# A change to a kernel

A Trainium2 kernel in raw Bass. Each change is traced through the code before it is run; then its result is given, and at the end why.

## The inputs

From the reference program:

~~~python
D_MODEL = 1024
BATCH = 1
SEQ = 256
DEPTH = 2
GRID_W = 64
CTX_LEN = 256
HEAD_DIM = 64
N_SLOTS = D_MODEL // HEAD_DIM
CONV_CH = D_MODEL // 2
CONV_W = 3
NA_HEADS = N_SLOTS // 2
NA_ROWS = 8
NA_COLS = 16
SWA_HEADS = N_SLOTS // 2
SWA_KV_HEADS = max(1, SWA_HEADS // 4)
SWA_WINDOW = 128
BLOCK = 128
DIFF_HEADS = N_SLOTS // 4
D_FF = 256 * math.ceil(8 * D_MODEL / 3 / 256)
N_EXPERTS = 8
TOP_K = 2
D_FF_EXPERT = D_FF // 2
ROPE_THETA = 10000.0
EPS = 1e-6
NEG = -1e30
N_EVEN = (DEPTH + 1) // 2
N_ODD = DEPTH // 2
NA_W = NA_HEADS * HEAD_DIM
EV_Q = 3 * CONV_CH + NA_W
EV_KV = 2 * NA_W
EV_OUT = CONV_CH + NA_W
C_Q = SWA_HEADS * HEAD_DIM
C_KV = SWA_KV_HEADS * HEAD_DIM
D_QK = DIFF_HEADS * 2 * HEAD_DIM
D_V = DIFF_HEADS * 2 * HEAD_DIM
OD_Q = C_Q + D_QK
OD_KV = 2 * C_KV + D_QK + D_V
OD_OUT = C_Q + D_V
DEPTH_2 = 1
A_HEAD_DIM = 64
A_HEADS_PER_GROUP = 4
A_GROUPS = ((128, 1), (512, 4), (2048, 16))
A_HEADS = A_HEADS_PER_GROUP * len(A_GROUPS)
B_HEADS = 8
B_NOPE = 64
def setup_inputs(seed=0):
    out = dict(first_inputs(seed))
    for name, value in second_inputs(seed + 1).items():
        if name != "x":
            out[name + "_2"] = value
    return out
def setup_inputs(seed=0):
    import zlib
    import numpy as np
    out = dict(_drawn_inputs(seed))
    spreads = {}
    factors = {'ev_q_g': 8.0,
     'ev_k_g': 8.0,
     'ev_rpb': 8.0,
     'od_cq_g': 8.0,
     'od_ck_g': 8.0,
     'od_sink': 8.0,
     'od_dq_g': 8.0,
     'od_dk_g': 5.448,
     'od_lam_q1': 3.032,
     'od_lam_k2': 5.406,
     'b_gate_2': 8.0,
     'mla_q_norm_2': 3.251,
     'od_subln_g': 3.112}
    for name, (base, spread) in spreads.items():
        noise = np.random.default_rng([zlib.crc32(name.encode()), seed]).standard_normal(out[name].shape)
        drawn = base * np.exp(spread * noise) if base else spread * noise
        out[name] = jnp.asarray(drawn.astype(out[name].dtype))
    for name, factor in factors.items():
        out[name] = (out[name] * factor).astype(out[name].dtype)
    return out
~~~

## The kernel

This version passes the check below. Parts that the changes do not touch are left out, as marked.

~~~python
import math
from contextlib import ExitStack
import numpy as np
import concourse.bass as bass
from concourse import mybir
F32 = mybir.dt.float32
R32 = mybir.dt.float32r
U32 = mybir.dt.uint32
I32 = mybir.dt.int32
ALU = mybir.AluOpType
ACT = mybir.ActivationFunctionType
AX = mybir.AxisListType
D = 1024
NEG = -1e30
EPS = 1e-6
LAM_INIT = 0.8 - 0.6 * math.exp(-0.3 * 1)
KT = D // 128
(IDN, SEL, ROPC, ROPS, RAC, RAS, RMC, RMS, COLM, IOT, REV, NCORE) = (
# ... lines 19 to 25 stand in the diff
    "ev_w_in": (1, 1024, 3072), "ev_conv_w": (1, 3, 512), "ev_q_g": (1, 64), "ev_k_g": (1, 64),
    "ev_rpb": (1, 8, 15, 31), "ev_w_out": (1, 1024, 1024), "ffn_w1": (1, 1024, 2816),
    "ffn_w3": (1, 1024, 2816), "ffn_w2": (1, 2816, 1024), "od_w_in": (1, 1024, 2304),
    "od_cq_g": (1, 64), "od_ck_g": (1, 64), "od_sink": (1, 8), "od_dq_g": (1, 64),
# ... lines 30 to 36 left out
    "norm_mlp_pre_2": (1024,), "w_ff1_2": (1024, 4096), "w_ff2_2": (4096, 1024),
    "norm_mlp_post_2": (1024,),
}
def constants():
# ... lines 41 to 48 stand in the diff
    ang = (pos[:, :, None] * inv).astype(f).reshape(256, 32)
    inva = (f(500000.0) ** (-(np.arange(8, dtype=f) * f(2.0) / f(16)))).astype(f)
    anga = (t.astype(f)[:, None] * inva).astype(f)
    invm = (f(10000.0) ** (-(np.arange(16, dtype=f) * f(2.0) / f(32)))).astype(f)
# ... lines 53 to 56 left out
            c[:, base_c + i * w:base_c + (i + 1) * w] = np.cos(a[i * 128:(i + 1) * 128])
            c[:, base_s + i * w:base_s + (i + 1) * w] = np.sin(a[i * 128:(i + 1) * 128])
    col = np.arange(64)
    c0 = np.clip(col - 8, 0, 48)
# ... lines 61 to 67 stand in the diff
    masks = [dist <= 128]
    for dil in (1, 4, 16):
        masks.append((dist % dil == 0) & (dist // dil <= 64))
    for n, m in enumerate(masks):
        m = np.where(m, 0.0, NEG).astype(f)
        for i in range(2):
            at = SWAM + n * 512 + i * 256
            c[:, at:at + 256] = m[i * 128:(i + 1) * 128]
# ... lines 76 to 79 left out
class Tok:
    def __init__(self, eng):
        self.eng, self.used, self.sem, self.val = eng, False, None, None
class Queue:
# ... lines 84 to 86 left out
    def __call__(self, fn, *waits, dma=None):
        t = Tok(self.name)
        self.cur.append((self.wanted(waits), fn, t, dma))
# ... lines 90 to 92 left out
    def wanted(self, waits):
        ws, todo = [], list(waits)
# ... lines 95 to 102 left out
    def mark(self):
        m = []
        self.cur.append(m)
        return m
# ... lines 107 to 119 left out
    def number(self, sem):
        n = 0
        for _, _, t, dma in walk(self.items):
            if t.used and dma is None:
                n += 1
                t.sem, t.val = sem, n
    def emit(self, eng, flag, items=None, seen=None):
        seen = {} if seen is None else seen
        for x in self.items if items is None else items:
# ... lines 129 to 131 left out
            if isinstance(x, Branch):
                steps = {}
                for _, _, t, dma in walk(x.items):
                    sm, v, by = (dma[0], dma[1], 16) if dma else (t.sem, t.val, 1)
# ... lines 136 to 138 left out
                for w in x.waits:
                    eng.wait_ge(w.sem, w.val)
# ... lines 141 to 149 left out
            ws, fn, t, dma = x
            for w in ws:
                if w.eng == self.name == "pe":
                    continue
                if seen.get(id(w.sem), 0) < w.val:
                    eng.wait_ge(w.sem, w.val)
                    seen[id(w.sem)] = w.val
            ins = fn(eng)
            if t.used and dma is None:
                ins.then_inc(t.sem, 1)
class Branch:
    def __init__(self, waits):
        self.items, self.waits = [], waits
# ... lines 163 to 168 left out
class Slot:
    def __init__(self, ap, sem=None):
        self.ap, self.sem, self.n, self._free, self.held = ap, sem, 0, [], False
    @property
    def free(self):
        return self._free
    @free.setter
    def free(self, toks):
        self._free, self.held = toks, False
class Ring:
    def __init__(self, slots):
        self.slots, self.at = slots, 0
    def take(self, hold=True):
        s = self.slots[self.at % len(self.slots)]
        self.at += 1
        assert not (hold and s.held)
        s.held = hold
        return s
def build(nc, I, cst_d, scr_d, out_d, stage):
    ctx = ExitStack()
    with ctx:
        _build(nc, ctx, I, cst_d, scr_d, out_d, stage)
def _build(nc, ctx, I, cst_d, scr_d, out_d, stage):
    def sb(name, cols, dt=F32):
        return ctx.enter_context(nc.sbuf_tensor(name, [128, cols], dt))
    def sem(name):
        return ctx.enter_context(nc.semaphore(name))
    pe, act, dve, pool, sp = (Queue(n) for n in ("pe", "act", "dve", "pool", "sp"))
    engines = {"pe": pe, "act": act, "dve": dve, "pool": pool, "sp": sp}
    def dma(q, out, in_, s, count, *waits):
        q(lambda e: e.dma_start(out, in_).then_inc(s, 16), *waits, dma=(s, count))
        d = Tok("dma")
        d.sem, d.val = s, count
        return d
# ... lines 203 to 205 left out
    def finish(flag=None):
        while open_phases:
            open_phases[-1].close()
        return _finish(nc, ctx, engines, h_t, hready, out_d, s_out, dma, sem, flag)
    cst = sb("cst", NCORE)
# ... lines 211 to 230 stand in the diff
    s_vec = sem("s_vec")
    s_h = sem("s_h")
    s_scr = sem("s_scr")
    s_bias = sem("s_bias")
    s_out = sem("s_out")
    s_l1 = sem("s_l1")
    s_b2 = sem("s_b2")
    class Phase:
        count = 0
        def __init__(self):
# ... lines 241 to 243 left out
            self.name = f"ph{Phase.count}_"
            self.n = 0
        def __call__(self, cols, dt=F32, parts=128):
            self.n += 1
            return self.stack.enter_context(nc.sbuf_tensor(f"{self.name}{self.n}", [parts, cols], dt))[:, :]
        def pair(self, cols):
            return self(cols, R32), self(cols, R32)
        def slots(self, n, cols, dt=F32):
            return Ring([Slot(self(cols, dt)) for _ in range(n)])
# ... lines 253 to 287 stand in the diff
        d = dve(lambda e: e.tensor_tensor(lo, src, hi.bitcast(F32), ALU.subtract), a, *waits)
        return [a, d]
    def sub(x, *idx):
        return tuple(y[idx] for y in x)
# ... lines 292 to 296 left out
    def mm(out, lhsT, rhs, start, stop, *waits):
        return pe(lambda e: e.matmul(out, lhsT, rhs, start=start, stop=stop), *waits)
    def tr(out, in_, *waits):
        p = in_.shape[0]
        return pe(lambda e: e.transpose(out, in_, cst[0:p, IDN:IDN + p]), *waits)
    def tt(q, out, a, b, op, *waits):
        return q(lambda e: e.tensor_tensor(out, a, b, op), *waits)
# ... lines 304 to 309 left out
    def af(out, in_, func, *waits, bias=None, scale=None, accum=None):
# ... lines 311 to 318 left out
    def copy(q, out, in_, *waits):
        if q is act:
            return af(out, in_, ACT.Copy, *waits)
        return q(lambda e: e.tensor_copy(out, in_), *waits)
# ... lines 323 to 335 left out
    rows = {}
    at = 0
    vec_loads = []
    for name, src, n in (
        ("c", I["c"][0], 8), ("cc", I["c_ctx"], 8), ("n1a", I["norm1_g"][0], 8), ("n1b", I["norm1_g"][1], 8),
        ("n2a", I["norm2_g"][0], 8), ("n2b", I["norm2_g"][1], 8), ("mixpre", I["norm_mix_pre_2"], 8),
        ("mlppre", I["norm_mlp_pre_2"], 8), ("conv", I["ev_conv_w"][0].rearrange("a b -> (a b)"), 12),
        ("qn", I["mla_q_norm_2"], 4), ("kvn", I["mla_kv_norm_2"], 2), ("sub", I["od_subln_g"][0], 1),
    ):
        rows[name] = at
        vec_loads.append((vr1[at:at + n, :], src.rearrange("(a b) -> a b", b=128)))
        at += n
    for name in ("ev_q_g", "ev_k_g"):
        rows[name] = at
        for j in range(2):
            vec_loads.append((vr1[at:at + 1, 64 * j:64 * j + 64], I[name]))
        at += 1
    vec_loads.append((vr2[0:96, :], I["ada_b"].rearrange("l (a b) -> (l a) b", b=128)))
    load(act, cst[:, :], cst_d[:, 0:NCORE], s_small, c_small)
    for n, (o, i_) in enumerate(vec_loads):
        c_vec[0] += 16
        t_vec = dma(act, o, i_, s_vec, c_vec[0], z_vr)
    t_cst = load(act, SM[0:1, 0:1], cst_d[0:1, 0:1], s_small, c_small)
    xs_d = [I["x"][0, 0:128, :], I["x"][0, 128:256, :], I["ctx"][0, 0:128, :], I["ctx"][0, 128:256, :]]
# ... lines 360 to 438 stand in the diff
        t = ts(dve, ss, ss, 1.0 / w, ALU.mult, EPS, ALU.add, *waits)
        return tt(pool, ss, ss, EXPO[:, 0:1].broadcast_to([128, n]) if n > 1 else EXPO[:, 0:1], ALU.pow, t, z_e)
    def norm_T(tiles, ready, xs, tmps, group, out, col0, *waits):
        toks = []
        for t in range(2):
            ss = SS[:, t:t + 1]
            x = xs.take()
            a = af(x.ap, tiles[t], ACT.Square, ready[t], *waits, x.free, ssf[t], accum=ss)
            r = rstd(ss, 1, D, a)
# ... lines 448 to 452 left out
        for k0 in range(0, KT, 2):
# ... lines 454 to 460 left out
            for k in range(k0, k0 + 2):
# ... lines 462 to 465 left out
                else:
                    fr.append(ts(dve, o_, i_, sc(k), ALU.mult, sh(k), ALU.add, p, gt, tm.free, *waits))
            b.free = [fr[-1]]
            e = parts(v3(tm.ap, 2), sub(out, slice(None), slice(k0, k0 + 2), slice(col0, col0 + 256)), fr, *waits)
# ... lines 470 to 479 left out
    def head_norm(src, nh, hd, dst, ready, ss, sq, *waits):
        w = nh * hd
        a = af(sq[:, 0:w], src, ACT.Square, ready, *waits)
# ... lines 483 to 485 left out
        t2 = tt(dve, dst.rearrange("p (h d) -> p h d", d=hd), src.rearrange("p (h d) -> p h d", d=hd),
                ss[:, 0:nh].rearrange("p (h o) -> p h o", o=1).broadcast_to([128, nh, hd]), ALU.mult, r, *waits)
        return t2
    def attention(units, P, PT, after, filler=()):
# ... lines 490 to 493 left out
        def scores(u):
            u["P"] = []
            for i, (qs, keys) in enumerate(u["qk"]):
                b = ring5.take()
                at = 0
# ... lines 499 to 505 left out
                at = 0
# ... lines 507 to 558 left out
    def residual(dst, ps, g, tmp, *waits):
        t = tt(dve, tmp, ps, g, ALU.mult, *waits)
        t2 = tt(pool, dst, dst, tmp, ALU.add, t, *waits)
        return t, t2
    def proj(x, nt, K, src, n, ready, banks, last=True):
        bs = [banks.take() for _ in range(nt)]
        kc = 2048 // n
        for k0 in range(0, K, kc):
            m = min(kc, K - k0)
            w, tw, s = wload(src[k0 * 128:(k0 + m) * 128, :], m, n)
# ... lines 569 to 577 left out
    def feat(x, src, f0, m, ntok, ready, banks):
        w, tw, s = wload(src[:, f0 * 128:(f0 + m) * 128], KT, m * 128)
        per = 512 // ntok
        res = []
        for j in range(m):
            if j % per == 0:
                b = banks.take()
            o = (j % per) * ntok
            for k in range(KT):
                p = mm3(b.ap[:, o:o + ntok], sub(w, slice(None), k, slice(j * 128, (j + 1) * 128)),
                        sub(x, slice(None), k, slice(0, ntok)), k == 0, k == KT - 1, tw, ready, b.free)
            if j % per == per - 1 or j == m - 1:
                res.append((b, p))
        s.free = [p]
        return res
    hready = [t_h] * 4
    def out_proj(w_src, yT, yready, nt, gate, gtok, tmps, tmpfree):
        ends = [None] * nt
        for half in range(2):
            for t, (b, p) in enumerate(proj(yT, nt, KT, w_src[:, half * 512:half * 512 + 512], 512, yready, ring6)):
                tm = tmps[(half * nt + t) % len(tmps)]
                g = gate[:, (t // 2) * D + half * 512:(t // 2) * D + half * 512 + 512]
                t1, t2 = residual(h_t[t][:, half * 512:half * 512 + 512], b.ap[:, :], g, tm.ap, p, gtok, tm.free,
                                  tmpfree, hready[t])
                b.free = [t1]
                tm.free = [t2]
# ... lines 604 to 615 stand in the diff
    L0 = Phase()
    QT, KTT, V = L0(2048), L0(2048), L0(2048)
    YC = v3(L0.pair(2048), 4)
    BREV = (L0(2048), L0(2048))
    LA = Phase()
    AT4 = v3(LA.pair(4096), KT)
    XS = LA.slots(2, 1024)
    TM = LA.slots(3, 512)
# ... lines 624 to 626 left out
    dep = [r_sh1["t"], r_sc1["t"]]
    g0 = mod_group("n1a", sh1, sc1, 0, dep)
    g1 = mod_group("n1a", sh1, sc1, 1, dep)
    a_ready = norm_T(h_t[0:2], hready[0:2], XS, TM, g0, AT4, 0, fz) + \
        norm_T(h_t[2:4], hready[2:4], XS, TM, g1, AT4, 256, fz)
    z_rp = pool(lambda e: e.memset(RP, 0.0), fz)
    t_rp = dma(pool, RP[0:120, 48:79], I["ev_rpb"][0].rearrange("h r c -> (h r) c"), s_scr, 16, z_rp)
    t_sc = dma(pool, scr_d[:, :], RP[0:120, :], s_scr, 32, t_rp)
    nb = 0
    for i in range(2):
        for rr in range(2):
            for h in range(8):
                src = bass.AP(tensor=scr_d.tensor, offset=(h * 15 + 7 - 2 * i - rr) * 128,
# ... lines 640 to 654 left out
    for which in range(3):
        res = proj(AT4, 4, KT, I["ev_w_in"][0, :, 1536 + which * 512:2048 + which * 512], 512, a_ready, ring8)
        for t, (b, p) in enumerate(res):
# ... lines 658 to 671 left out
            dst = (QT3, KT3)[which][:, :, t * 128:(t + 1) * 128]
            src = b2.ap[:, :].rearrange("p (c t) -> p c t", c=4)
# ... lines 674 to 681 left out
    for jj in range(2):
        ps = [feat(AT4, I["ev_w_in"][0, :, c0:c0 + 512], 2 * jj, 2, 512, a_ready, ring8) for c0 in (512, 1024, 0)]
        for j in (2 * jj, 2 * jj + 1):
# ... lines 685 to 693 left out
            e3 = ts(dve, cv3, CU3[:, :, 0:256], VT[:, rows["conv"] + j:rows["conv"] + j + 1], ALU.mult, None, None,
                    e2, t_vt, cvfree[j % 3])
            e4 = stt(cv3, CU3[:, :, 1:257], VT[:, rows["conv"] + 4 + j:rows["conv"] + 5 + j], cv3, ALU.mult, ALU.add, e3)
            e5 = stt(cv3, CU3[:, :, 2:258], VT[:, rows["conv"] + 8 + j:rows["conv"] + 9 + j], cv3, ALU.mult, ALU.add, e4)
# ... lines 698 to 700 left out
            e7 = parts(CV, sub(YC, slice(None), j), e6)
# ... lines 702 to 704 left out
    LA.close()
    LB = Phase()
    YNT = v3(LB.pair(2048), 4)
    P = [LB(512) for _ in range(4)]
# ... lines 709 to 717 stand in the diff
    y_ready = []
    def finish_tile(bank, den, tok, nh, hd, yslot, dstT, at, *waits):
        rd = dve(lambda e: e.reciprocal(den, den), tok, *waits)
        e = tt(dve, yslot.ap[:, 0:nh * hd].rearrange("p (h d) -> p h d", d=hd),
               bank.ap[:, 0:nh * hd].rearrange("p (h d) -> p h d", d=hd),
               den.rearrange("p (h o) -> p h o", o=1).broadcast_to([128, nh, hd]), ALU.mult, rd, yslot.free, *waits)
        bank.free = [e]
        return to_T(yslot, e, nh * hd // 128, dstT, at, *waits)
    def to_T(yslot, e, nchunk, dst, at, *waits):
        b = ring5.take()
        for c in range(nchunk):
            t = tr(b.ap[:, c * 128:(c + 1) * 128], yslot.ap[:, c * 128:(c + 1) * 128], e, b.free)
        yslot.free = [t]
        src = b.ap[:, 0:nchunk * 128].rearrange("p (c t) -> p c t", c=nchunk)
        r = parts(src, sub(dst, slice(None), slice(0, nchunk), slice(at, at + 128)), t, *waits)
        b.free = r
        return r
    for t in range(4):
        ob = oring.take(False)
        ofree = list(ob.free)
        for h in range(8):
# ... lines 739 to 752 left out
            units.append(dict(skew=True, qk=[(q, keys)], v=v, o=ob.ap[:, h * 64:(h + 1) * 64], neg=[NEGM[:, n_:n_ + 1]],
                              den=[DEN[:, n_:n_ + 1]], pre=[qk_done, t_bm], done=done,
                              ofree=(lambda ob=ob, h=h: ob.free if h == 0 else None)))
    attention(units, P, PTb, f1, fill)
    f2 = fence()
    out_proj(I["ev_w_out"][0], [sub(YC, slice(None), k) for k in range(4)] + [sub(YNT, slice(None), k) for k in range(4)],
             [conv_done, y_ready], 4, GBC, [r_g1["t"]], TMPS, f2)
# ... lines 760 to 768 stand in the diff
    L0.close()
    LF = Phase()
    AT4 = v3(LF.pair(4096), KT)
    LX = Phase()
    XS, TM = LX.slots(2, 1024), LX.slots(3, 512)
    gr = [mod_group("n2a", sh2, sc2, v, dep) for v in range(2)]
    a_ready = norm_T(h_t[0:2], hready[0:2], XS, TM, gr[0], AT4, 0, f3) + \
        norm_T(h_t[2:4], hready[2:4], XS, TM, gr[1], AT4, 256, f3)
    f4 = fence()
    LX.close()
    HID = v3(LF.pair(11 * 512), 11)
# ... lines 780 to 791 stand in the diff
                r1[j][0].free = [e1]
                e2 = tt(dve, th.ap, sl.ap, r3[j][0].ap[:, :], ALU.mult, e1, r3[j][1], th.free, f4)
                r3[j][0].free = [e2]
                sl.free = [e2]
                e3 = parts(th.ap, sub(HID, slice(None), f0_ + j), e2, hfree)
                th.free = e3
                hid_ready[f0_ + j] = e3
# ... lines 799 to 805 stand in the diff
                                  GBC[:, (t // 2) * D + half * 512:(t // 2) * D + half * 512 + 512],
                                  tm.ap, p, r_g2["t"], tm.free, hready[t], f4)
                b.free = [t1]
                tm.free = [t2]
# ... lines 810 to 837 stand in the diff
    MSK = A3(512)
    GAIN = A3(256)
    LV = A3(256)
    SNK = A3(8)
    c_l1 = [0]
    for i, nm in enumerate(("od_cq_g", "od_ck_g", "od_dq_g", "od_dk_g")):
        c_l1[0] += 16
        dma(act, GAIN[:, i * 64:(i + 1) * 64], I[nm].broadcast_to([128, 64]), s_l1, c_l1[0], f5)
    for i, nm in enumerate(("od_lam_q1", "od_lam_k1", "od_lam_q2", "od_lam_k2")):
        c_l1[0] += 16
        dma(act, LV[:, i * 64:(i + 1) * 64], I[nm].broadcast_to([128, 64]), s_l1, c_l1[0], f5)
# ... lines 849 to 851 left out
    dma(act, SUBG, I["od_subln_g"].broadcast_to([128, 128]), s_l1, c_l1[0] - 16, f5)
    dma(act, SNK, I["od_sink"].broadcast_to([128, 8]), s_l1, c_l1[0], f5)
    c_l1[0] += 16
    t_l1 = dma(act, MSK, cst_d[:, SWAM:SWAM + 512], s_l1, c_l1[0], f5)
# ... lines 856 to 882 left out
    AT4 = v3(A3.pair(4096), KT)
    LX = Phase()
    XS, TM = LX.slots(2, 1024), LX.slots(3, 512)
    dep = [r_sh1["t"], r_sc1["t"]]
    gr = [mod_group("n1b", sh1, sc1, v, dep) for v in range(2)]
    a_ready = norm_T(h_t[0:2], hready[0:2], XS, TM, gr[0], AT4, 0, f5) + \
# ... lines 889 to 894 left out
    XN = Ring([Slot(A3(512)) for _ in range(2)])
    XR = Ring([Slot(A3(512)) for _ in range(3)])
    XT = Ring([Slot(A3(512)) for _ in range(2)])
# ... lines 898 to 900 left out
    def rope(x, g, i, nh, dst, tmp, ready, *waits):
# ... lines 902 to 904 left out
        a = tt(dve, dst.rearrange("p (h f) -> p h f", h=nh), x.rearrange("p (h f) -> p h f", h=nh), tc, ALU.mult,
               ready, t_tab, *waits)
        for r_ in range(2):
            tsv = TS5[:, g, i, :, r_, :].rearrange("p (o q) f -> p o q f", o=1).broadcast_to([128, nh, 2, 16])
            b = tt(pool, t4[:, :, :, r_, :], x4[:, :, :, 1 - r_, :], tsv, ALU.mult, ready, t_tab, *waits)
        return tt(dve, dst, dst, tmp, ALU.add, a, b)
    def qkv_unit(b, at, w, g, t, p, dst3, dup):
# ... lines 912 to 914 left out
        ss.free = sq.free = [n_]
# ... lines 916 to 922 left out
        xn.free = [r]
# ... lines 924 to 930 left out
        src = xt if dup else xr
        for c in range(nc_):
            tp = tr(b2.ap[:, c * 128:(c + 1) * 128], src.ap[:, c * 128:(c + 1) * 128], r, b2.free)
        xr.free = [tp]
        xt.free = xt.free + [tp]
        e = copy(either(), dst3[:, 0:nc_, t * 128:(t + 1) * 128],
                 b2.ap[:, 0:nc_ * 128].rearrange("p (c t) -> p c t", c=nc_), tp, f6)
        b2.free = [e]
# ... lines 939 to 958 left out
    f7 = fence()
    P = [XN.slots[0].ap, XN.slots[1].ap, XR.slots[0].ap, XR.slots[1].ap]
    PTb = [XT.slots[0].ap, XT.slots[1].ap]
    yn_slots = [Slot(SQ.slots[0].ap), Slot(SQ.slots[1].ap)]
    units = []
# ... lines 964 to 987 left out
    for t in range(2):
        ob = oring.take(False)
        for h in range(4):
# ... lines 991 to 996 left out
            def done(tok, t=t, h=h, ob=ob):
                if h == 3:
                    ys = yn_slots[t % 2]
                    ss, sq = ssn.take(), dslots[0]
                    e = head_norm(ob.ap[:, :], 4, 128, ys.ap, tok, ss.ap, sq.ap, ys.free, ss.free, sq.free, f7)
# ... lines 1002 to 1004 left out
                           SUBG.rearrange("p (o f) -> p o f", o=1).broadcast_to([128, 4, 128]), ALU.mult, e, t_sub)
                    y_ready.append(to_T(ys, e, 4, sub(YT, slice(None), slice(4, 8)), t * 128))
            units.append(dict(qk=qk, v=v, o=ob.ap[:, h * 128:(h + 1) * 128],
                              neg=[NEGM[:, n_:n_ + 1], NEGM[:, n_ + 1:n_ + 2]],
# ... lines 1009 to 1015 stand in the diff
    if stage == 3:
        return finish()
    f9 = fence()
    A3.close()
    M = Phase()
    XSP = [M.pair(1024) for _ in range(2)]
    CM = M(NMOE)
    GATE, SELM, RANK = M(16), M(16), M(16)
    RW = M(64).rearrange("p (k e) -> p k e", k=KT)
    LG, MX, IX = M(16), M(16), M(16)
    IXu, FLG = M(16, U32), M(2, I32)
    MACC = [M(1024) for _ in range(2)]
    s_rw = sem("s_rw")
    dma(act, CM, cst_d[:, NCORE:NCORE + NMOE], s_rw, 16, f9)
    t_rw = dma(act, RW, I["moe_router"][0].rearrange("(k p) e -> p k e", p=128), s_rw, 32, f9)
    LX = Phase()
    XS = LX.slots(2, 1024)
    XT32 = LX(2048).rearrange("p (k t) -> p k t", k=KT)
# ... lines 1034 to 1043 left out
    a_ready = []
# ... lines 1045 to 1053 left out
        b.free = [e]
# ... lines 1055 to 1061 left out
    b.free = [e]
# ... lines 1063 to 1083 left out
    up, on = CM[:, UPPER:UPPER + 128], CM[:, ONES:ONES + 128]
    mm(b.ap[:, 0:8], up, SELM[:, 0:8], True, True, gate_t, b.free, t_rw)
    mm(b.ap[:, 8:16], up, SELM[:, 8:16], True, False)
    mm(b.ap[:, 8:16], on, SELM[:, 0:8], False, True)
    mm(b.ap[:, 16:24], on, SELM[:, 0:8], True, False)
    p = mm(b.ap[:, 16:24], on, SELM[:, 8:16], False, True)
    t_rank = copy(dve, RANK, b.ap[:, 0:16], p, f9)
    cntv = b.ap[:, 16:24]
    m = dve(lambda e_: e_.tensor_reduce(MX[:, 7:8], cntv, AX.X, ALU.max), p, gate_t)
    m2 = ts(dve, FLG[:, 0:1], MX[:, 7:8], float(CAP), ALU.is_gt, None, None, m)
    b.free = [t_rank, m]
    f10 = fence()
    LX.close()
    PM = [v3(M(1024, R32), 8) for _ in range(2)]
    XG = v3(M.pair(1024), KT)
    TMG = M.slots(2, 512)
    SIL, HD = M.slots(2, 512), M.slots(2, 512)
# ... lines 1101 to 1112 stand in the diff
    onehot = {}
    def make_onehot(base, free):
        for ex in range(8):
            for t in range(2):
                c = t * 8 + ex
                src = CM[:, IOTS:IOTS + 128]
# ... lines 1119 to 1124 left out
                onehot[ex, t] = ts(dve, PM[t][:, ex, :], src, rk, ALU.is_equal, SELM[:, c:c + 1], ALU.mult, t_rank, q,
                                   free, m2)
    SHR = M(16)
    def gather(ex):
        b = ring8.take()
# ... lines 1130 to 1133 left out
        b.free = [e]
# ... lines 1135 to 1156 left out
    def hidden(ex, f0_, fw, ready):
        b1, b3 = ring8.take(), ring8.take()
        for k0 in (0, 4):
            for nm, b in (("moe_w1", b1), ("moe_w3", b3)):
                w, tw, s_ = wload(I[nm][0, ex, k0 * 128:(k0 + 4) * 128, f0_:f0_ + fw], 4, fw)
# ... lines 1162 to 1169 left out
        b1.free = [e1]
        e2 = tt(dve, hd.ap[:, 0:fw], sl.ap[:, 0:fw], b3.ap[:, 0:fw], ALU.mult, e1, p, hd.free, f10)
        b3.free = [e2]
        sl.free = [e2]
# ... lines 1174 to 1179 left out
        hd.free = [p]
        r = parts(b.ap[:, 0:fw].rearrange("p (k n) -> p k n", k=n),
                  sub(HT, slice(None), slice(f0_ // 128, f0_ // 128 + n)), p, HTf)
        b.free = r
        return r
    def scatter(ex, pt, pte, yr):
        for t in range(2):
            for half in range(2):
# ... lines 1188 to 1191 left out
                dst = MACC[t][:, hs]
# ... lines 1193 to 1199 left out
        pt.free = [p]
        YPf[:] = [p]
    CH = ((0, 512), (512, 512), (1024, 384))
    def experts():
        nxt = gather(0)
        late = None
        for ex in range(8):
            pt, pte, ready = nxt
# ... lines 1208 to 1216 left out
            for k0 in range(0, 11, 2):
                m_ = min(2, 11 - k0)
                w, tw, s_ = wload(I["moe_w2"][0, ex, k0 * 128:(k0 + m_) * 128, :], m_, 1024)
# ... lines 1220 to 1237 left out
    make_onehot(0, f10)
    experts()
    del ahead[:]
    fb = fence()
    for q in (pe, act, dve, sp):
        q.branch(m2)
    make_onehot(CAP, fb)
    experts()
    for q in (pe, act, dve, sp):
        q.join()
    del ahead[:]
    fb = fence()
    for t in range(2):
# ... lines 1251 to 1258 stand in the diff
    S = Phase()
    PG = S(1024)
    BG = GBC
    dma(act, BG[0:1, :], I["b_gate_2"].rearrange("(o n) -> o n", o=1), s_b2, 16, f11)
    t_b2 = dma(act, PG, I["norm_mix_post_2"].rearrange("(o n) -> o n", o=1).broadcast_to([128, D]), s_b2, 32, f11)
    GA = [S(2048) for _ in range(2)]
    QA = v3(S(6 * 256), 6)
    KA = v3(S(6 * 256), 6)
    VA = v3(S(2 * 768), 2)
    QCT = v3(S.pair(4 * 256), 4)
    KCT = v3(S.pair(2 * 256), 2)
    KPE = S(64)
    XR = S.slots(3, 512)
    RT = S.slots(2, 384)
    SQ = S.slots(2, 512)
    SA = Phase()
    AT2 = v3(SA.pair(2048), KT)
    LX = Phase()
    XS, TM = LX.slots(2, 1024), LX.slots(3, 512)
    a_ready = norm_T(h_t[0:2], hready[0:2], XS, TM, ((lambda k: col("mixpre", k)), None, [t_vt]), AT2, 0, f11)
# ... lines 1279 to 1281 left out
    for n in range(6):
        res = proj(AT2, 2, KT, I["w_in_2"][:, n * 384:(n + 1) * 384], 384, a_ready, ring8)
        for t, (b, p) in enumerate(res):
# ... lines 1285 to 1309 left out
            dst = (QA if n < 2 else KA)[:, (n % 2) * 3:(n % 2) * 3 + 3, t * 128:(t + 1) * 128]
# ... lines 1311 to 1315 left out
    for c0, w_, wr, nm, dst in ((2304, 512, 512, "qn", QCT), (2816, 288, 256, "kvn", KCT)):
# ... lines 1317 to 1351 left out
        rt.free = [r]
# ... lines 1353 to 1366 left out
    SC = Phase()
    MSK = SC(1536)
    P = [SC(256) for _ in range(4)]
    PTb = [SC(256) for _ in range(2)]
    YA = [Slot(SC(256)) for _ in range(2)]
    QM, KM = v3(SC(2048), 8), v3(SC(2048), 8)
    s_m2 = sem("s_m2")
    t_msk = dma(act, MSK, cst_d[:, DILM:DILM + 1536], s_m2, 16, f13)
    units = []
# ... lines 1376 to 1378 left out
    for t in range(2):
        oa, obk = oring.take(False), oring.take(False)
        for h in range(12):
# ... lines 1382 to 1387 left out
            at = (g % 2) * 256 + hh * 64 if g < 2 else hh * 64
            n_ = t * 12 + h
            def done(tok, t=t, h=h, oa=oa, obk=obk):
# ... lines 1391 to 1409 left out
                t3 = v3(XR.slots[t].ap[:, 0:256], 4)
# ... lines 1411 to 1441 left out
        for half in range(2):
# ... lines 1443 to 1446 left out
        for half in range(2):
# ... lines 1448 to 1472 left out
        rt.free = rtb.free = [r]
        kpe = KPE[:, t * 32:(t + 1) * 32].rearrange("p (o f) -> p o f", o=1).broadcast_to([128, 8, 32])
        kr = copy(pool, k4[:, :, 64:96], kpe, t_kpe[t], f14, kfree)
        for x_, dst, dep_ in ((x4, QM, [r]), (k4, KM, [es, kr])):
# ... lines 1477 to 1487 left out
    units = []
# ... lines 1489 to 1511 left out
        for half in range(2):
# ... lines 1513 to 1547 left out
    for half in range(2):
# ... lines 1549 to 1559 left out
    T = Phase()
    PG2 = T(1024)
    s_pg = sem("s_pg")
    t_pg = dma(act, PG2, I["norm_mlp_post_2"].rearrange("(o n) -> o n", o=1).broadcast_to([128, D]), s_pg, 16, f18)
    AT2 = v3(T.pair(2048), KT)
    LX = Phase()
    XS, TM = LX.slots(2, 1024), LX.slots(3, 512)
    a_ready = norm_T(h_t[0:2], hready[0:2], XS, TM, ((lambda k: col("mlppre", k)), None, [t_vt]), AT2, 0, f18)
    f19 = fence()
# ... lines 1569 to 1574 stand in the diff
    for f0_ in range(0, 32, 2):
        for b, p in feat(AT2, I["w_ff1_2"], f0_, 2, 256, a_ready, ring4):
            r, q = RL.take(), RL.take()
            e = af(r.ap, b.ap[:, :], ACT.Relu, p, r.free, f19)
            b.free = [e]
            e2 = tt(dve, q.ap, r.ap, r.ap, ALU.mult, e, q.free, f19)
            r.free = [e2]
            e3 = parts(v3(q.ap, 2), sub(HID, slice(None), slice(f0_, f0_ + 2)), e2, f19)
            q.free = e3
            hid_ready += [e3, e3]
    yr = [[], []]
    for k0 in range(0, 32, 2):
        w, tw, s = wload(I["w_ff2_2"][k0 * 128:(k0 + 2) * 128, :], 2, 1024)
        for t in range(2):
            for half in range(2):
                bk = PS[4 + t * 2 + half]
# ... lines 1591 to 1597 left out
        s.free = [p]
    hready[0:2] = post_norm(YO, yr, PG2, t_pg, JK)
    return finish(FLG[0:1, 0:1])
def _finish(nc, ctx, engines, h_t, hready, out_d, s_out, dma, sem, flag):
    sp = engines["sp"]
    for t in range(2):
        last = dma(sp, out_d[0, t * 128:(t + 1) * 128, :], h_t[t], s_out, 16 * (t + 1), hready[t])
    sems = {n: sem(f"s_{n}") for n in engines}
# ... lines 1606 to 1609 left out
    def _(e):
# ... lines 1611 to 1613 left out
    def _(e):
        engines["pe"].emit(e, flag)
    @block.scalar
    def _(e):
        engines["act"].emit(e, flag)
    @block.vector
    def _(e):
        engines["dve"].emit(e, flag)
    @block.gpsimd
    def _(e):
        engines["pool"].emit(e, flag)
def kernel(**inputs):
# ... lines 1626 to 1633 left out
    cst = constants()
    arrays["in_constants"] = cst
    cst_d = nc.dram_tensor("in_constants", cst.shape, F32, kind="ExternalInput").ap()
    scr_d = nc.dram_tensor("bias_scratch", (120, 128), F32, kind="Internal").ap()
# ... lines 1638 to 1642 left out
~~~

## The check

Each version is built for the chip and then run in the instruction-level simulator with its race detector on. The run must end, and the outputs must be finite and agree with the reference within bounds. A version can fail by a data race, a semaphore race, a deadlock, NaN or inf, wrong values, a read of memory that it has not written, or a refusal by the build. The simulator fills memory that was never written with NaN and refuses most reads of bytes that still belong to an earlier tile.

## Change 1, to the kernel above

~~~diff
--- before.py
+++ after.py
@@ -19,7 +19,7 @@
     0, 128, 384, 448, 512, 528, 544, 576, 608, 672, 680, 808)
 IOTS, UPPER, ONES, NMOE = 0, 128, 256, 384
 SWAM, DILM, NCONST = NCORE + NMOE, NCORE + NMOE + 512, NCORE + NMOE + 2048
-CAP = 64
+CAP = 128
 SHAPES = {
     "x": (1, 256, 1024), "c": (1, 1024), "ctx": (1, 256, 1024), "c_ctx": (1024,),
     "ada_w": (2, 1024, 6144), "ada_b": (2, 6144), "norm1_g": (2, 1024), "norm2_g": (2, 1024),
@@ -41,8 +41,8 @@
     f = np.float32
     c = np.zeros((128, NCONST), f)
     c[:, IDN:IDN + 128] = np.eye(128, dtype=f)
-    c[0, SEL:SEL + 128] = 1.0
-    c[1, SEL + 128:SEL + 256] = 1.0
+    for v in range(2):
+        c[[v, v + 2, 4], SEL + v * 128:SEL + (v + 1) * 128] = 1.0
     t = np.arange(256)
     pos = np.stack([t // 64, t % 64], -1).astype(f)
     inv = (f(10000.0) ** (-np.arange(16, dtype=f) / f(16))).astype(f)
@@ -61,7 +61,6 @@
     ok = (col[None, :] >= c0[:, None]) & (col[None, :] < c0[:, None] + 16)
     c[:, COLM:COLM + 64] = np.tile(np.where(ok, 0.0, NEG).astype(f)[::-1], (2, 1))
     c[:, NCORE + IOTS:NCORE + IOTS + 128] = np.arange(128)
-    c[:, NCORE + IOTS + 64:NCORE + IOTS + 128] = -5000.0
     c[:, NCORE + UPPER:NCORE + UPPER + 128] = np.triu(np.ones((128, 128), f), 1)
     c[:, NCORE + ONES:NCORE + ONES + 128] = 1.0
     dist = np.abs(t[:, None] - t[None, :])
@@ -211,20 +210,21 @@
     ident = cst[:, IDN:IDN + 128]
     H = sb("H", 4 * D)
     h_t = [H[:, t * D:(t + 1) * D] for t in range(4)]
-    raws = [Slot(sb(f"raw{i}", 2048), sem(f"s_raw{i}")) for i in range(3)]
-    pairs = [Slot((sb(f"whi{i}", 2048, R32), sb(f"wlo{i}", 2048, R32))) for i in range(2)]
-    rawring, pairring = Ring(raws), Ring(pairs)
+    rawring = Ring([Slot(sb(f"raw{i}", 2048), sem(f"s_raw{i}")) for i in range(2)])
+    more_raws = [Slot(None, sem(f"s_more{i}")) for i in range(3)]
+    pairring = Ring([Slot((sb(f"whi{i}", 2048, R32), sb(f"wlo{i}", 2048, R32))) for i in range(3)])
     VT = sb("VT", 256)
-    MODT = sb("MODT", 160)
+    MODT = sb("MODT", 128)
+    STQ = sb("STQ", 32, R32)[:, :].rearrange("p (k v) -> p k v", v=4)
     GBC = sb("GBC", 2048)
     SM = sb("SM", 320)
     EXPO = sb("EXPO", 2)
-    ARb = ctx.enter_context(nc.sbuf_tensor("ARb", [2, D], F32))
-    GROW = ctx.enter_context(nc.sbuf_tensor("GROW", [2, 512], F32))
+    growring = Ring([Slot(ctx.enter_context(nc.sbuf_tensor(f"GROW{i}", [5, 512], F32))) for i in range(2)])
     PS = [Slot(ctx.enter_context(nc.psum_tensor(f"ps{i}", [128, 512], F32))) for i in range(8)]
     ring6 = Ring(PS[0:6])
     ring4 = Ring(PS[0:4])
     ring5 = Ring(PS[0:5])
+    ring7 = Ring(PS[0:5] + PS[6:8])
     ring8 = Ring(PS)
     oring = Ring(PS[6:8])
     s_small = sem("s_small")
@@ -253,35 +253,39 @@
         def close(self):
             open_phases.remove(self)
             self.stack.close()
+    def more_slots(phase, n, m, free):
+        for x in more_raws[:n]:
+            x.ap = phase(2048)
+            x.free = list(free)
+            rawring.slots.append(x)
+        for _ in range(m):
+            x = Slot(phase.pair(2048))
+            x.free = list(free)
+            pairring.slots.append(x)
+    def fewer_slots():
+        del rawring.slots[2:]
+        del pairring.slots[3:]
+        del ahead[3 - 1:]
     def v3(x, k):
         if isinstance(x, tuple):
             return tuple(v3(y, k) for y in x)
         return x.rearrange("p (k n) -> p k n", k=k)
     ahead = []
-    def wraw(src, k, n, alone=True):
-        if alone:
-            del ahead[:]
-        s = rawring.take()
-        v = s.ap[:, 0:k * n].rearrange("p (k n) -> p k n", k=k)
-        s.n += 16
-        t = dma(sp, v, src.rearrange("(k p) n -> p k n", p=128), s.sem, s.n, s.free)
-        return v, t, s
     def wload(src, k, n):
-        v, t, s = wraw(src, k, n, False)
-        p = pairring.take()
+        s, p = rawring.take(), pairring.take()
         hi, lo = (x[:, 0:k * n] for x in p.ap)
         raw = s.ap[:, 0:k * n]
+        s.n += 16
+        t = dma(sp, v3(raw, k), src.rearrange("(k p) n -> p k n", p=128), s.sem, s.n, s.free)
         free = list(p.free)
-        if len(ahead) >= len(pairring.slots) - 1:
-            ma, md = ahead.pop(0)
-        else:
-            ma, md = act.mark(), dve.mark()
+        spare = len(pairring.slots) - 1
+        ma, md = ahead.pop(0) if len(ahead) >= spare else (act.mark(), dve.mark())
         a = act.into(ma, lambda e: e.activation(hi, raw, ACT.Copy), t, free)
         d = dve.into(md, lambda e: e.tensor_tensor(lo, raw, hi.bitcast(F32), ALU.subtract), t, a, free)
         s.free = [a, d]
-        while len(ahead) < len(pairring.slots) - 1:
+        while len(ahead) < spare:
             ahead.append((act.mark(), dve.mark()))
-        return tuple(x.rearrange("p (k n) -> p k n", k=k) for x in (hi, lo)), [a, d], p
+        return (v3(hi, k), v3(lo, k)), [a, d], p
     def parts(src, dst, *waits):
         hi, lo = dst
         a = act(lambda e: e.activation(hi, src, ACT.Copy), *waits)
@@ -360,79 +364,62 @@
     for t in range(4):
         t_h = load(act, h_t[t], xs_d[t], s_h, c_h)
     s_arb = sem("s_arb")
-    c_arb = [0]
-    arb_free = []
     z_e = dve(lambda e: e.memset(EXPO[:, :], -0.5))
     b0 = ring6.take()
     tr(b0.ap[:, 0:128], vr1, t_vec, t_cst, z_vr)
     t = tr(b0.ap[:, 128:256], vr2)
     t_vt = copy(dve, VT[:, :], b0.ap[:, 0:256], t)
     b0.free = [t_vt]
-    ST = SM[:, 8:24].rearrange("p (k v) -> p k v", v=2)
     sg = af(SM[:, 24:40], VT[:, 0:16], ACT.Silu, t_vt)
-    t_st = copy(dve, ST, SM[:, 24:40].rearrange("p (v k) -> p k v", v=2), sg)
+    t_st = parts(SM[:, 24:40].rearrange("p (v k) -> p k v", v=2), (STQ[:, :, 0:2], STQ[:, :, 2:4]), sg)
     def col(name, k=0):
         return VT[:, rows[name] + k:rows[name] + k + 1]
-    def mod_cols(l, part, dst, nv):
-        bank = {}
-        out = {}
-        def step(qq):
-            w, tw, s = wraw(I["ada_w"][l, :, part * D + qq * 256:part * D + qq * 256 + 256], KT, 256)
-            if qq == 0:
-                bank["b"] = modring.take()
-            b = bank["b"]
-            for j in range(2):
-                o = b.ap[:, (qq * 2 + j) * 2:(qq * 2 + j) * 2 + nv]
-                for k in range(KT):
-                    t = mm(o, w[:, k, j * 128:(j + 1) * 128], ST[:, k, 0:nv], k == 0, k == KT - 1, tw, t_st,
-                           b.free)
-            s.free = [t]
-            if qq == 3:
-                src = b.ap[:, 0:16].rearrange("p (k v) -> p k v", v=2)[:, :, 0:nv]
-                d = dst.rearrange("p (k v) -> p k v", v=2)[:, :, 0:nv]
-                bias = VT[:, 128 + l * 48 + part * 8:128 + l * 48 + part * 8 + 8]
-                for v in range(nv):
-                    t2 = tt(dve, d[:, :, v], src[:, :, v], bias, ALU.add, t, t_vt)
-                b.free = [t2]
-                out["t"] = t2
-        return [lambda: step(0), lambda: step(1), lambda: step(2), lambda: step(3)], out
-    def mod_rows(l, g, nv, dst, free):
+    modring = Ring(PS[5:6])
+    c_arb = [0]
+    def modulation(l, part, dst, banks, nv=2, rows=False, free=None):
         out, st = {}, {}
-        at_b = (2 + 3 * g) * D
-        def step(half, kh):
-            at_ = (2 + 3 * g) * D + half * 512
-            if half == 0 and kh == 0:
-                for i in range(nv):
-                    c_arb[0] += 16
-                    st["arb"] = dma(pool, ARb[i:i + 1, :], I["ada_b"][l:l + 1, at_b:at_b + D], s_arb, c_arb[0],
-                                    list(arb_free))
-            w, tw, s = wraw(I["ada_w"][l, kh * 512:kh * 512 + 512, at_:at_ + 512], 4, 512)
+        def product(half, kh):
+            at = part * D + half * 512
+            w, tw, s = wload(I["ada_w"][l, kh * 512:kh * 512 + 512, at:at + 512], 4, 512)
             if kh == 0:
                 st["b"] = modring.take()
+                g = st["g"] = growring.take()
+                c_arb[0] += 16
+                st["bias"] = dma(pool, g.ap[4:5, :], I["ada_b"][l:l + 1, at:at + 512], s_arb, c_arb[0], list(g.free))
             b = st["b"]
             for k in range(4):
-                t = mm(b.ap[0:nv, :], ST[:, kh * 4 + k, 0:nv], w[:, k, :], kh + k == 0, kh + k == 4, tw, t_st,
-                       b.free)
+                for i in range(2):
+                    t = mm(b.ap[0:4, :], STQ[:, kh * 4 + k, :], w[i][:, k, :], kh + k + i == 0,
+                           kh + k + i == 5, tw, t_st, b.free)
             s.free = [t]
-            if kh == 0:
-                return
-            grow = GROW[0:nv, :]
-            t = tt(dve, grow, b.ap[0:nv, :], ARb[0:nv, half * 512:half * 512 + 512], ALU.add,
-                   t, st["arb"], list(gfree))
-            b.free = [t]
-            arb_free[:] = [t]
-            gnew = []
-            for v in range(nv):
-                b = modring.take()
-                t2 = mm(b.ap[:, :], cst[0:nv, SEL + v * 128:SEL + v * 128 + 128], grow, True, True, t, b.free, t_cst)
-                gnew.append(t2)
-                t3 = copy(act, dst[:, v * D + half * 512:v * D + half * 512 + 512], b.ap[:, :], t2, free)
-                b.free = [t3]
-                out["t"] = t3
-            gfree[:] = gnew
-        return [lambda: step(0, 0), lambda: step(0, 1), lambda: step(1, 0), lambda: step(1, 1)], out
-    gfree = []
-    modring = Ring(PS[5:6])
+            if kh == 1:
+                g = st["g"]
+                r = copy(dve, g.ap[0:4, :], b.ap[0:4, :], t, list(g.free))
+                b.free = [r]
+                st[half] = (g, [r, st["bias"]])
+        def spread(half):
+            g, ready = st[half]
+            if rows:
+                for v in range(nv):
+                    b = banks.take()
+                    t = mm(b.ap[:, :], cst[0:5, SEL + v * 128:SEL + v * 128 + 128], g.ap[:, :], True, True, ready,
+                           b.free, t_cst)
+                    o = dst[:, v * D + half * 512:v * D + half * 512 + 512]
+                    out["t"] = copy(act, o, b.ap[:, :], t, free)
+                    b.free = [out["t"]]
+            else:
+                sel = cst[0:5, SEL:SEL + 256].rearrange("p (v c) -> p v c", v=2)[:, :, 0]
+                b = banks.take()
+                for j in range(4):
+                    t = mm(b.ap[:, j * 2:j * 2 + 2], g.ap[:, j * 128:(j + 1) * 128], sel, True, True, ready, b.free,
+                           t_cst)
+                out["t"] = copy(dve, dst[:, half * 8:half * 8 + 8], b.ap[:, 0:8], t, free)
+                b.free = [out["t"]]
+            g.free = [t]
+        def third():
+            product(1, 0)
+            spread(0)
+        return [lambda: product(0, 0), lambda: product(0, 1), third, lambda: product(1, 1), lambda: spread(1)], out
     SS = SM[:, 40:72]
     nss = [0]
     def rstd(ss, n, w, *waits):
@@ -604,12 +591,10 @@
                 ends[t] = t2
         for t in range(nt):
             hready[t] = ends[t]
-    sh1, sc1, sh2, sc2 = (MODT[:, i * 16:(i + 1) * 16] for i in range(4))
-    st, r_sh1 = mod_cols(0, 0, sh1, 2)
-    for f in st:
-        f()
-    st, r_sc1 = mod_cols(0, 1, sc1, 2)
-    for f in st:
+    sh1, sc1, sh2, sc2, sh1b, sc1b, sh2b, sc2b = (MODT[:, i * 16:(i + 1) * 16] for i in range(8))
+    st, r_sh1 = modulation(0, 0, sh1, ring5)
+    st2, r_sc1 = modulation(0, 1, sc1, ring5)
+    for f in st + st2:
         f()
     fz = fence()
     P0.close()
@@ -709,9 +694,9 @@
     PTb = [LB(512) for _ in range(2)]
     yn_slots = [Slot(LB(512)) for _ in range(2)]
     TMPS = [Slot(LB(512)) for _ in range(4)]
-    st_g1, r_g1 = mod_rows(0, 0, 2, GBC, None)
-    st_a, r_sh2 = mod_cols(0, 3, sh2, 2)
-    st_b, r_sc2 = mod_cols(0, 4, sc2, 2)
+    st_g1, r_g1 = modulation(0, 2, GBC, ring5, rows=True)
+    st_a, r_sh2 = modulation(0, 3, sh2, ring5)
+    st_b, r_sc2 = modulation(0, 4, sc2, ring5)
     fill = st_g1 + st_a + st_b
     NEGM, DEN = SM[:, 144:176], SM[:, 176:208]
     units = []
@@ -760,9 +745,6 @@
     f3 = fence()
     if stage == 1:
         return finish()
-    st, r_g2 = mod_rows(0, 1, 2, GBC, f3)
-    for f in st:
-        f()
     dep = [r_sh2["t"], r_sc2["t"]]
     f3 = fence()
     LB.close()
@@ -780,12 +762,24 @@
     SIL, THD = LF.slots(3, 512), LF.slots(3, 512)
     TMPS = [Slot(LF(512)) for _ in range(4)]
     hfree = f4
+    more_slots(LF, 1, 0, f4)
+    fill, r_g2 = modulation(0, 5, GBC, ring7, rows=True, free=f3)
+    st, r_sh1 = modulation(1, 0, sh1b, ring7)
+    st2, r_sc1 = modulation(1, 1, sc1b, ring7)
+    st3, r_sh2 = modulation(1, 3, sh2b, ring7)
+    st4, r_sc2 = modulation(1, 4, sc2b, ring7)
+    fill += st + st2 + st3 + st4
+    def step():
+        if fill:
+            fill.pop(0)()
     for blk in range(2):
         hid_ready = [None] * 11
         for f0_ in range(0, 11, 2):
             m = min(2, 11 - f0_)
-            r1 = feat(AT4, I["ffn_w1"][0, :, blk * 1408:(blk + 1) * 1408], f0_, m, 512, a_ready, ring8)
-            r3 = feat(AT4, I["ffn_w3"][0, :, blk * 1408:(blk + 1) * 1408], f0_, m, 512, a_ready, ring8)
+            r1 = feat(AT4, I["ffn_w1"][0, :, blk * 1408:(blk + 1) * 1408], f0_, m, 512, a_ready, ring7)
+            step()
+            r3 = feat(AT4, I["ffn_w3"][0, :, blk * 1408:(blk + 1) * 1408], f0_, m, 512, a_ready, ring7)
+            step()
             for j in range(m):
                 sl, th = SIL.take(), THD.take()
                 e1 = af(sl.ap, r1[j][0].ap[:, :], ACT.Silu, r1[j][1], sl.free, f4)
@@ -799,7 +793,7 @@
         ends = [None] * 4
         for half in range(2):
             res = proj([sub(HID, slice(None), k) for k in range(11)], 4, 11,
-                       I["ffn_w2"][0, blk * 1408:(blk + 1) * 1408, half * 512:half * 512 + 512], 512, hid_ready, ring8)
+                       I["ffn_w2"][0, blk * 1408:(blk + 1) * 1408, half * 512:half * 512 + 512], 512, hid_ready, ring7)
             for t, (b, p) in enumerate(res):
                 tm = TMPS[t]
                 t1, t2 = residual(h_t[t][:, half * 512:half * 512 + 512], b.ap[:, :],
@@ -810,28 +804,17 @@
                 ends[t] = t2
         hfree = [p]
         hready[:] = ends
+    while fill:
+        step()
+    fewer_slots()
     if stage == 2:
         return finish()
     f5 = fence()
-    for i, (part, dst, nv) in enumerate(((0, sh1, 2), (1, sc1, 2), (3, sh2, 1), (4, sc2, 1))):
-        st, r = mod_cols(1, part, dst, nv)
-        for f in st:
-            f()
-        if i == 0:
-            r_sh1 = r
-        elif i == 1:
-            r_sc1 = r
-        elif i == 2:
-            r_sh2 = r
-        else:
-            r_sc2 = r
     G1BC, G2BC = GBC[:, 0:D], GBC[:, D:2 * D]
-    st, r_g1 = mod_rows(1, 0, 1, G1BC, f5)
-    for f in st:
-        f()
-    st, r_g2 = mod_rows(1, 1, 1, G2BC, f5)
-    for f in st:
-        f()
+    st, r_g1 = modulation(1, 2, G1BC, ring5, nv=1, rows=True, free=f5)
+    st2, r_g2 = modulation(1, 5, G2BC, ring5, nv=1, rows=True, free=f5)
+    fill = st + st2
+    sh1, sc1, sh2, sc2 = sh1b, sc1b, sh2b, sc2b
     f5 = fence()
     LF.close()
     A3 = Phase()
@@ -1009,7 +992,7 @@
                               den=[DEN[:, n_:n_ + 1], DEN[:, n_ + 1:n_ + 2]], dd=DEN[:, n_:n_ + 2],
                               rd=RD[:, n_:n_ + 2], lam=LM[:, 4:5], diff=True, pre=[qk_done, t_lam, t_sub], done=done,
                               ofree=(lambda ob=ob, h=h: ob.free if h == 0 else None)))
-    attention(units, P, PTb, f7)
+    attention(units, P, PTb, f7, fill)
     f8 = fence()
     TMPS = [Slot(CQT[:, i * 512:(i + 1) * 512]) for i in range(2)] + [Slot(DQT[:, i * 512:(i + 1) * 512]) for i in range(2)]
     out_proj(I["od_w_out"][0], YT, y_ready, 2, G1BC, [r_g1["t"]], TMPS, f8)
@@ -1101,12 +1084,7 @@
     HT = v3(M.pair(1408), 11)
     PT = [Slot(M(256, R32)) for _ in range(2)]
     YP = M.pair(1024)
-    xraws = [Slot(M(2048), sem(f"s_xraw{i}")) for i in range(1)]
-    xpairs = [Slot(M.pair(2048)) for i in range(1)]
-    for x in xraws + xpairs:
-        x.free = list(f10)
-    rawring.slots += xraws
-    pairring.slots += xpairs
+    more_slots(M, 3, 0, f10)
     XGf, HTf, YPf = [f10], [f10], [f10]
     ptr = Ring(PT)
     macc = [[None, None], [None, None]]
@@ -1251,8 +1229,7 @@
         a = tt(dve, MACC[t], MACC[t], G2BC, ALU.mult, macc[t], r_g2["t"])
         hready[t] = tt(dve, h_t[t], h_t[t], MACC[t], ALU.add, a, hready[t])
     f11 = fence()
-    del rawring.slots[3:]
-    del pairring.slots[2:]
+    fewer_slots()
     M.close()
     if stage == 4:
         return finish(FLG[0:1, 0:1])
@@ -1569,6 +1546,7 @@
     LX.close()
     HID = v3(T.pair(32 * 256), 32)
     RL = T.slots(2, 512)
+    more_slots(T, 1, 0, f19)
     YO = [T(1024) for _ in range(2)]
     JK = T(1024)
     hid_ready = []
~~~

### Trace

1. Hunks in order.
- `CAP` becomes 128, and the -5000 half of `IOTS` goes.
- `SEL` gets ones in rows {v, v+2, 4}.
- Raw slots go from 3 to 2 and pairs from 2 to 3. `more_raws` holds three semaphores with no memory. `MODT` shrinks to 128 and `STQ` is new. `ARb` goes, two `GROW` tiles [5, 512] come, and `ring7` is banks 0-4, 6, 7.
- `more_slots`/`fewer_slots` are new, and `wload` absorbs `wraw`.
- `modulation` replaces `mod_cols` and `mod_rows`, using bank 5, `growring` and `s_arb`.
- The prologue and L0's filler call it. The FFN interleaves 24 of 25 steps. The layer-1 gates move into the second attention.
- M gets three extra raws, T and LF one each.

2. Arithmetic of `product`. `kh + k + i == 0` holds only at (0,0,0), and `== 5` only at (1,3,1), so there is one start and one stop over 16 matmuls. Rows 0,1 are the high parts of the two vectors, rows 2,3 the low parts, row 4 the bias. `SEL` for v=0 sums 0,2,4 and for v=1 sums 1,3,4. The sums are right.

3. Is the column layout right? Half 0 writes `dst[:, 0:8]`, with column j*2+v for chunk j; half 1 writes 8:16. That is the (k v) order the old `dst.rearrange` used. The four one-shot matmuls share one bank, but each start clears only bits, not data, as the Trainium skill's PSUM page states, and none accumulates. Correct.

4. New tiles. DVE writes `g.ap[0:4, :]`, starting at partition 0; the Pool DMA writes partition 4; PE reads 0:5 after `[r, st["bias"]]`. All five rows are written. `STQ` columns 0:2 and 2:4 come from `parts`, and `t_st` waits for both.

5. Does a ring assert on a held slot? Bank 5 is taken at kh 0 and freed at kh 1, before the next take. `growring`: half 0 takes slot 0, half 1 takes slot 1, `spread(0)` frees slot 0, `spread(1)` frees slot 1; the next modulation starts with slot 0. In the FFN, r1 holds two banks, r3 two, and a row spread takes two. Spread steps are 2, 4, 7, 9 and so on; the pairs (2,3), (4,5), (6,7), (8,9) hold at most one spread each, so the seven-bank ring never wraps onto r1. Attention's own ring use is left out.

6. Space. Base in bytes: 3232 + 16384 + 16384 + 49152 + 1024 + 512 + 128 + 8192 + 1280 + 8 + 4096 = 100392. T: 16384 + 4096 + 65536 + 4096 + 8192 + 8192 + 4096 = 110592. Together 210984, against about 212,800; it fits by about 1,800. LF gives 32768 + 45056 + 12288 + 8192 + 8192 = 106496, total 206888. LA's printed tiles come to 104448 with L0; its other lines are left out, so its total cannot be formed.

7. `wload` order. Cast n sits at a mark made by call n-2. It waits for DMA n, which waits in turn for raw slot n-2's casts, placed earlier, and for the pair of n-3, whose matmuls were emitted before that mark. No cycle arises. Extra raws carry `free` from f4, f10 or f19, and `fewer_slots` drops them before their phases close.

8. `s_arb` next. The line is `c_arb[0] += 16` and `st["bias"] = dma(pool, g.ap[4:5, :], ..., s_arb, c_arb[0], list(g.free))`. One counter and one semaphore serve both `GROW` slots. First modulation: half 0 issues DMA 1 into GROW0 with `g.free == []`, target 16. `third` runs `product(1, 0)`, which issues DMA 2 into GROW1, again with `g.free == []`, target 32. Pool therefore issues both with no wait between them.

9. Question: what does `spread(0)` wait for? Its `ready` is `[r, st["bias"]]` with the bias token at 16, so PE does `wait_ge(s_arb, 16)`. `product(1, 0)` overwrites `st["bias"]`, but the tuple in `st[0]` keeps the token of 16. DMA 2 may be in flight at that wait, and its 16 increments can meet it while DMA 1's row is still missing. The Trainium skill's DMA page says that two DMAs in flight sharing a semaphore let a wait pass before the first has landed, and that DMAs through one engine are not ordered.

10. Could another wait close it? `r` waits for the matmuls of half 0, which depend on weight loads on the `s_raw` semaphores, not on `s_arb`. PE takes no earlier `s_arb` wait. That the weights take long makes the bad case unlikely in time, but orders nothing. Neither DMA waits on the other. The overlap recurs: DMA 3 (target 48) waits only for GROW0's reader, that is for `spread(0)`, so it can be in flight beside DMA 2 when `spread(1)` waits for 32.

11. How did the removed code avoid this? `mod_rows` issued both bias DMAs together, waited only for the second's total, and issued the next pair after `arb_free`. That wait needed all increments outstanding. Other shared semaphores among the printed lines (`s_vec`, `s_h`, `s_rw`, `s_b2`) are likewise waited at their totals, and `s_scr` chains 16 before 32. Only the new use waits at an intermediate value while a later DMA on the same semaphore is unordered.

12. Remaining places. `CAP` 128 matches the 128 slots of `IOTS`, and the second pass uses base `CAP`. The FFN gate's copies into `GBC` wait `free=f3`, after layer 0's readers. `r_g2["t"]` exists by the sixth step, ahead of the block's residual. Whether attention drains all ten steps in the layer-1 filler is in left-out lines.

13. Weighing: the arithmetic, rings and visible space hold. The first fault met is in the first modulation, where the wait for 16 on `s_arb` can be met by either of two unordered DMAs. It lies in the issue structure on every schedule. The doubt left is whether the detector takes two DMAs of one Pool queue as ordered. The forecast is a semaphore race.

Verdict before the run: it fails with a semaphore race (chance of passing: 35 in 100).

### Result

The version failed with a semaphore race.

~~~text
SemaphoreRace: PE (I-1506) waits for semaphore $113 s_arb >= 16, which can be met by Pool (I-20451) (incremented it to 16) and also by Pool (I-20452) (incremented it to 32): on hardware the wait may pass after either.
~~~

## Trying a fix

Steps 8 and 9 found this: PE's wait `s_arb >= 16` belongs to `spread(0)`, and Pool's I-20451 and I-20452 are the two unordered bias DMAs reaching 16 and 32. Each `GROW` slot needs its own semaphore and count, which also mends the later waits of step 10.

~~~diff
--- before.py
+++ after.py
@@ -220,5 +220,6 @@
     SM = sb("SM", 320)
     EXPO = sb("EXPO", 2)
-    growring = Ring([Slot(ctx.enter_context(nc.sbuf_tensor(f"GROW{i}", [5, 512], F32))) for i in range(2)])
+    growring = Ring([Slot(ctx.enter_context(nc.sbuf_tensor(f"GROW{i}", [5, 512], F32)), sem(f"s_grow{i}"))
+                     for i in range(2)])
     PS = [Slot(ctx.enter_context(nc.psum_tensor(f"ps{i}", [128, 512], F32))) for i in range(8)]
     ring6 = Ring(PS[0:6])
@@ -364,5 +365,4 @@
     for t in range(4):
         t_h = load(act, h_t[t], xs_d[t], s_h, c_h)
-    s_arb = sem("s_arb")
     z_e = dve(lambda e: e.memset(EXPO[:, :], -0.5))
     b0 = ring6.take()
@@ -376,5 +376,4 @@
         return VT[:, rows[name] + k:rows[name] + k + 1]
     modring = Ring(PS[5:6])
-    c_arb = [0]
     def modulation(l, part, dst, banks, nv=2, rows=False, free=None):
         out, st = {}, {}
@@ -385,6 +384,6 @@
                 st["b"] = modring.take()
                 g = st["g"] = growring.take()
-                c_arb[0] += 16
-                st["bias"] = dma(pool, g.ap[4:5, :], I["ada_b"][l:l + 1, at:at + 512], s_arb, c_arb[0], list(g.free))
+                g.n += 16
+                st["bias"] = dma(pool, g.ap[4:5, :], I["ada_b"][l:l + 1, at:at + 512], g.sem, g.n, list(g.free))
             b = st["b"]
             for k in range(4):
~~~

On one slot's semaphore, the next bias DMA waits through `g.free` for a PE matmul that follows PE's wait for the previous count, so every later increment is ordered after that wait. The other slot increments another semaphore. No SBUF is added, and the semaphore total rises by one, with the failing one numbered 113 of the 256 on the core, of which some are reserved. A second fault in left-out lines, hidden until now, is the main risk. Chance of passing: 84 in 100.

The patched version deadlocked.

~~~text
DeadlockException: Deadlock detected!
simulate(): machine quiescent with 39 timeline(s) still parked — deadlock:
  core 0 I-14087: parked on SemWait { wait: SyncWait { sync_type: semaphore, id: 103, ant_name: Some("s_more1"), wait_mode: sem_ge_imm, wait_value: Some(16), wait_reg: None }, receive_overhead_ns: 8 }
  core 0 I-14089: parked on DeviceAcquire { device: Engine { engine: Activation, component: WAIT_STAGE }, role: OTHER, parts: DeviceParts { mask: 65535, mode: 0 } }
  core 0 I-17537: parked on SemWait { wait: SyncWait { sync_type: semaphore, id: 119, ant_name: Some("s_act"), wait_mode: sem_ge_imm, wait_value: Some(351), wait_reg: None }, receive_overhead_ns: 11 }
  core 0 I-20750: parked on SemWait { wait: SyncWait { sync_type: semaphore, id: 120, ant_name: Some("s_dve"), wait_mode: sem_ge_imm, wait_value: Some(716), wait_reg: None }, receive_overhead_ns: 35 }
[cut]
~~~

### A second try, on top of the first

The run shows the `s_arb` race gone and a deadlock that it hid. The cut message parks I-14087 at `s_more1` >= 16, with I-14089 on Activation behind it. Only `more_slots(M, 3, 0, f10)` adds the second extra raw slot, so 16 is that slot's first DMA, and it waits for `f10`. The change keeps two marks in `ahead`, made by weight loads before that fence. One of the first two loads in M takes the slot, and its Activation cast goes to such a mark. Cast waits for DMA, DMA for `f10`, and `f10` likely for Activation work behind the cast. Step 7 missed this. A repair must place casts from new slots behind their fence. Emptying `ahead` in `more_slots` does so for M, LF and T.

~~~diff
--- before.py
+++ after.py
@@ -256,4 +256,5 @@
             self.stack.close()
     def more_slots(phase, n, m, free):
+        del ahead[:]
         for x in more_raws[:n]:
             x.ap = phase(2048)
~~~

After `more_slots` empties `ahead`, the next `wload` makes its marks behind f4, f10 or f19, so each new slot's DMA waits only for work ahead of its casts. The casts of the following loads go to marks made there too, and a reused pair's matmuls still precede them. Space and semaphore counts stay the same. The risk is a further fault in M or later, including the branch and left-out lines, which the run may not have reached. Chance of passing: 85 in 100.

The patched version passed the check.

The run confirms that no checked race or deadlock remains and that the outputs agree; the patched version was not run on a chip. The patches cure both faults. Given up is the placing of the first two loads' casts at marks made before `more_slots`; the second load's casts still go to marks made one load early. In LF the first try's run got past this point without the second patch. That one of M's first two loads takes the slot was inferred, because loads before M are left out. That `f10` waits for Activation work behind the mark was inferred too, because the body of `fence` is left out; the pass fits both.

## Why change 1 failed

The rule that decides the race is in the message and on the Trainium skill's DMA page: two DMAs in flight that share a semaphore let an intermediate wait pass before the first has landed. The old `mod_rows` was protected by waiting for its total, with `arb_free` holding back the next loads.

A deadlock stood behind the race. An instruction placed early in an engine's queue must not wait for a DMA whose own wait reaches work later in that queue. A cast at a mark older than the fence in a new slot's `free` does exactly that when the fence waits for later work of the same engine. Before the change there were two pairs at that point, so `ahead` kept one such mark; with three it keeps two. That the single old mark met a slot without the fence is likely, but rests on left-out loads.

A chip is exposed to the race as well: the page reports stale data on trn2 from this pattern. Here PE could multiply an unfilled row 4.

The trace in hindsight. The forecast was right about the first fault. Steps 8 and 9 decided it.

Step 7: "waits in turn for raw slot n-2's casts" holds only with two raw slots; it is n-3 with three in LF and T, and n-5 with five in M. Its "No cycle arises" is false for M, as the first try's run showed: `ahead` can hold two marks made before the fence that a new slot's `free` carries. `del ahead[:]` in `more_slots` drops such marks, and the patched version passes with it; that line has no part in the race. Step 7 also says that "`fewer_slots` drops them before their phases close", which is false for T: the printed lines call `fewer_slots` for LF and M only, which is harmless because no load follows T.

The first result settles the doubt in step 13 about one Pool queue: the checker does not treat the increments of these two DMAs as ordered. The pass of the patched version bears on step 12: its outputs agree, so the layer-1 filler's steps were likely all run, though the lines that drain `fill` are left out.

To carry over. When a change makes loads into alternating buffers share one counting semaphore, check each wait below the running total: if a later load's increment is ordered neither after that wait nor after the increments that the wait counts, add such an order or give each buffer its own semaphore. When instructions are placed at earlier marks in a queue, check that what their loads wait for does not depend on work behind the mark in the same queue.
